# A change to a kernel

A Trainium2 kernel in Tile. Each change is traced through the code before it is run; then its result is given, and at the end why.

## The inputs

From the reference program:

~~~python
D_MODEL = 1024
BATCH = 1
SEQ = 512
DEPTH = 2
N_MIXERS = 4
DN_ALPHA = (2.0 * DEPTH) ** 0.25
DN_BETA = (8.0 * DEPTH) ** -0.25
LN_EPS = 1e-5
GDN_HEADS = 8
GDN_DK = D_MODEL // GDN_HEADS
GDN_DV = D_MODEL // GDN_HEADS
GDN_CONV = 4
GDN_CHUNK = 64
RET_HEADS = 4
RET_DK = D_MODEL // RET_HEADS
RET_DV = 2 * D_MODEL // RET_HEADS
RET_CHUNK = 128
RET_ROPE_BASE = 10000.0
GMLP_CHUNK = 128
GMLP_WIDTH = 2 * D_MODEL
GMLP_GROUPS = 8
SB_HEADS = 16
SB_DH = D_MODEL // SB_HEADS
SB_BLOCK = 128
FFN_HIDDEN = ((8 * D_MODEL // 3 + 255) // 256) * 256
FFN_CONV = 3
F32 = jnp.float32
DEPTH_2 = 1
HG_HEADS = 4
HG_HD = 128
HG_WIDTH = HG_HEADS * HG_HD
HG_CHUNK = 64
NSA_HEADS = 8
NSA_KV_HEADS = 2
NSA_HD = 64
NSA_GROUP = NSA_HEADS // NSA_KV_HEADS
NSA_WIDTH = NSA_HEADS * NSA_HD
NSA_KV_WIDTH = NSA_KV_HEADS * NSA_HD
N_BRANCH = 3
CMP_BLOCK = 32
CMP_STRIDE = 16
CMP_HIDDEN = 256
SLC_BLOCK = 64
SLC_TOPK = 16
SLC_Q_CHUNK = 64
WIN = 512
WIN_Q_BLOCK = 128
ROPE_DIM = NSA_HD // 4
def setup_inputs(seed=0):
    out = dict(first_inputs(seed))
    for name, value in second_inputs(seed + 1).items():
        if name != "x":
            out[name + "_2"] = value
    return out
def setup_inputs(seed=0):
    import zlib
    import numpy as np
    out = dict(_drawn_inputs(seed))
    spreads = {}
    factors = {'cond_b': 8.0,
     'ada_b': 4.429,
     'ffn_conv_b': 8.0,
     'gdn_norm_w': 8.0,
     'norm1_g_2': 6.833,
     'hg_norm_g_2': 22.073,
     'q_norm_g_2': 93.804,
     'k_norm_g_2': 30.593,
     'pe_cmp_2': 200.0,
     'norm2_g_2': 20.198,
     'conv_b_2': 20.775}
    for name, (base, spread) in spreads.items():
        noise = np.random.default_rng([zlib.crc32(name.encode()), seed]).standard_normal(out[name].shape)
        drawn = base * np.exp(spread * noise) if base else spread * noise
        out[name] = __import__('jax').numpy.asarray(drawn.astype(out[name].dtype))
    for name, factor in factors.items():
        out[name] = (out[name] * factor).astype(out[name].dtype)
    return out
~~~

## The kernel

This version passes the check below. Parts that the changes do not touch are left out, as marked.

~~~python
import math
from contextlib import ExitStack
from functools import partial
from itertools import chain, product
import numpy as np
import concourse.bass as bass
import concourse.tile as tile
from concourse import mybir
from concourse._compat import with_exitstack
import concourse._compat as _compat
def _warn_once_fixed(msg, *args, **kwargs):
    kwargs.pop("level", None)
# ... lines 13 to 23 left out
OP = mybir.AluOpType
AX = mybir.AxisListType
PSUM = bass.MemoryType.PSUM
P = 128
T = 512
# ... lines 29 to 105 left out
def kernel_body(ctx: ExitStack, tc: tile.TileContext, a, out: bass.AP):
# ... lines 107 to 125 left out
    V, A, G, PE = [Engine(e) for e in (nc.vector, nc.scalar, nc.gpsimd, nc.tensor)]
# ... lines 127 to 129 left out
    cpool = ctx.enter_context(tc.tile_pool(name="cpool", bufs=1))
    wpool = ctx.enter_context(tc.tile_pool(name="wpool", bufs=1))
    apool = ctx.enter_context(tc.tile_pool(name="apool", bufs=1))
    tpool = ctx.enter_context(tc.tile_pool(name="tpool", bufs=1))
    psum = ctx.enter_context(tc.tile_pool(name="psum", bufs=1, space=PSUM))
# ... lines 135 to 137 left out
    def act(o, i, func, **kw):
        name = SETS.get(func)
        if name is None:
            return A.activation(o, i, func, **kw)
        if table[0] != name:
            load = A.preload_act_table_set(name)
            for u in table[2]:
                nosync(load, u)
            table[:3] = [name, load, []]
        r = A.activation(o, i, func, **kw)
        nosync(r, table[1])
        table[2].append(r)
        return r
    UK = 2
    NA, NZ, NB, NT, NQ, NS = 48, 8, 3, 6, 10, 12
    def at(dt=F32, name="at"):
# ... lines 154 to 159 left out
        return tpool.tile([P, T], F32, name=name, tag="t", bufs=NT)
    def qt(name="qt", dt=F32):
        return tpool.tile([P, P], dt, name=name, tag="q", bufs=NQ)
    def sm(name="sm", n=64):
        return tpool.tile([P, 64], F32, name=name, tag="s", bufs=NS)[:, :n]
    def mmp(name="mm"):
        return psum.tile([P, T], F32, name=name, tag="mm", bufs=4)
    def psp(name="ps"):
        return psum.tile([P, T], F32, name=name, tag="ps", bufs=4)
# ... lines 169 to 187 left out
    mask_u, mask_a, sel_last = cst("mask_u"), cst("mask_a"), cst("sel_last")
    maskr = {}
    ident_r = cpool.tile([P, P], F32R, name="ident_r")
    V.tensor_copy(ident_r, ident)
    for mi, mk in ((0, mask_u), (32, mask_a)):
        maskr[mi] = cpool.tile([P, P], F32R, name="maskr%d" % mi)
        V.tensor_copy(maskr[mi], mk)
    ones = cpool.tile([P, P], F32, name="ones")
    V.memset(ones, 1.0)
    zero1 = cpool.tile([P, 1], F32, name="zero1")
    V.memset(zero1, 0.0)
    keep = cpool.tile([P, T], F32, name="keep")
    V.memset(keep, 1.0)
    V.memset(keep[:, 0:T:P], 0.0)
    def ccol(v, name):
        t_ = cpool.tile([P, 1], F32, name=name)
        V.memset(t_, v)
        return t_
    eps_l = ccol(1e-5 / (ALPHA * ALPHA), "eps_l")
    eps_r = ccol(1e-6, "eps_r")
    for half, src in ((0, vec), (1, vecb)):
        pv = psp("pv")
        for k in range(3):
            PE.transpose(pv[:, k * P:(k + 1) * P], src[:, k * P:(k + 1) * P], ident)
        V.tensor_copy(vecT[:, half * 384:half * 384 + 384], pv[:, :384])
    def col(name, k=0, n=1):
        o = VOFF[name] + k
        return vecT[:, o:o + n]
    ahead = {}
    def wload(src, k0, nk, c0):
        raw = wpool.tile([P, UK, 256], F32, name="wr", tag="wr", bufs=4)[:, :nk]
        SP.dma_start(raw, rows(src[k0 * P:(k0 + nk) * P, c0:c0 + 256]))
        return raw
    def wunit(src, k0, nk, c0):
        raw = ahead.pop((k0, c0)) if (k0, c0) in ahead else wload(src, k0, nk, c0)
        tick()
        return split_unit(raw, nk, 256)
    def split_unit(raw, nk, n):
        hi = wpool.tile([P, UK, 256], F32R, name="wh", tag="wh", bufs=3)[:, :nk, :n]
        lo = wpool.tile([P, UK, 256], F32R, name="wl", tag="wl", bufs=3)[:, :nk, :n]
        r = act(hi, raw, AF.Copy)
        if hold:
            nosync(r, hold[0])
            if len(hold) > 1:
                nosync(V.tensor_sub(lo, raw, hi), hold[1])
            else:
                G.tensor_tensor(lo, raw, hi, op=OP.subtract)
# ... lines 235 to 241 stand in the diff
        us += [u() for u in units[1:]]
        hold[:] = []
        return us
    def mm3(ps, w, h, first, last):
        PE.matmul(ps, w[0], h[0], start=first, stop=False)
        PE.matmul(ps, w[0], h[1], start=False, stop=False)
        pace[1] = PE.matmul(ps, w[1], h[0], start=False, stop=last)
    def skew(jobs):
        for t in range(max(len(j) + u for u, j in enumerate(jobs))):
            for u in range(len(jobs)):
                if 0 <= t - u < len(jobs[u]):
                    jobs[u][t - u]()
            yield
    def dense_fm(*args, **kw):
        for _ in dense_gen(*args, **kw):
            pass
    later = []
    ALL, HALF = slice(0, T), [slice(0, T // 2), slice(T // 2, T)]
    def dense_gen(hs, src, groups, evac, feed=None, split_last=False, late_low=False, mid=None):
        if callable(hs):
            hs = hs()
        kt = len(hs) if feed is None else 8
        def products(k, cells, ts=ALL, own=False):
            h = [x[:, ts] for x in hs[k]]
            start, end = k == 0 and (own or ts.start == 0), k == kt - 1 and (own or ts.stop == T)
            if gn or not late_low:
                for c, (ps, hi, lo) in enumerate(cells):
                    mm3(ps[:, ts], (hi, lo), h, start, end)
                    if mid and not gn:
                        mid(k, c)
                return
            for ps, hi, lo in cells:
                PE.matmul(ps[:, ts], hi, h[0], start=start, stop=False)
                PE.matmul(ps[:, ts], lo, h[0], start=False, stop=False)
            for ps, hi, lo in cells:
                pace[1] = PE.matmul(ps[:, ts], hi, h[1], start=False, stop=end)
        for gn, grp in enumerate(groups):
            pss = []
            apart = split_last and gn == len(groups) - 1
            for g in grp:
                pss.append([(mmp if len(pss) < 2 else psp)() for _ in range(2)])
            if apart:
                pss.append([psp() for _ in range(2)])
            held = []
            for k0 in range(0, kt, UK):
                nk = min(UK, kt - k0)
# ... lines 288 to 293 stand in the diff
                if apart and k0 >= kt - 2 * UK:
                    held += [(k0 + k, us[0][0][:, k], us[0][1][:, k]) for k in range(nk)]
                    continue
                for u, ts in enumerate(HALF if halves or apart else [ALL]):
                    if u and halves:
                        feed(k0, 1)
                        hold[:] = [table[7], table[4]]
                    for k in range(nk):
                        products(k0 + k, [(pss[u if apart else gi][n], hi[:, k, n * P:n * P + P],
                                           lo[:, k, n * P:n * P + P])
                                          for gi, (hi, lo) in enumerate(us) for n in range(2)], ts, apart)
                for x in later:
                    x[0] -= 1
                while later and later[0][0] <= 0:
                    later.pop(0)[1]()
                yield
            if held:
                for u, ts in enumerate(HALF):
                    for n in range(2):
                        for k, hi, lo in held:
                            products(k, [(pss[u][n], hi[:, n * P:n * P + P], lo[:, n * P:n * P + P])], ts, True)
                        while later:
                            later.pop(0)[1]()
                        evac(grp[0][1] * 2 + n, pss[u][n], ts)
                yield
                continue
            for _ in skew([evac(g[1] * 2 + n, pss[gi][n]) or [] for gi, g in enumerate(grp) for n in range(2)]):
                pass
    def dense_tm(hs, src, cols, evac, feed=None):
        kt = len(hs) if feed is None else 8
        ps = [psp("mmt") if feed and i in (1, 2) else mmp("mmt") for i in range(4)]
        for k0 in range(0, kt, UK):
# ... lines 326 to 331 stand in the diff
            for tiles in [[0, 1], [2, 3]] if halves else [range(4)]:
                if halves and tiles[0]:
                    feed(k0, 1)
                    hold[:] = [table[7], table[4]]
                for k, (u, (hi, lo)), i in product(range(k0, k0 + UK), enumerate(us), tiles):
                    ts = slice(i * P, (i + 1) * P)
                    o = ps[i][:, u * 256:u * 256 + 256]
                    hh, hl = hs[k][0][:, ts], hs[k][1][:, ts]
                    PE.matmul(o, hh, hi[:, k - k0], start=k + u == 0, stop=False)
                    PE.matmul(o, hh, lo[:, k - k0], start=False, stop=False)
                    pace[1] = PE.matmul(o, hl, hi[:, k - k0], start=False, stop=k == kt - 1 and u == len(us) - 1)
        for i in range(4):
            for u in range(len(cols)):
                evac[u](i, ps[i][:, u * 256:u * 256 + 256])
    def split(src, pool=None, names=("hh", "hl")):
        pool = pool or (at, at)
        hi, lo = pool[0](F32R, names[0]), pool[1](F32R, names[1])
        act(hi, src, AF.Copy)
        table[5] = V.tensor_sub(lo, src, hi)
        return hi, lo
# ... lines 352 to 358 stand in the diff
    first = []
    def feed_split(hs, k0, src, ca, cb, half=None, inner=None):
        if k0:
            for j in (k0, k0 + 1):
                hs.append(affine_split(src(j), ca(j), cb(j)))
            return
        if half == 0:
            first[:] = [[at(F32R, "hh") for _ in range(2)], [at(F32R, "hl") for _ in range(2)]]
            hs += list(zip(*first))
        ts = HALF[half]
        his, los = [[x[:, ts] for x in f] for f in first]
        f = tt("hf")
        fs = [f[:, t_] for t_ in HALF]
        x0 = src(0, ts)
        table[4] = V.tensor_scalar(his[0], x0, ca(0), cb(0), op0=OP.mult, op1=OP.add)
        table[7] = act(fs[0], x0, AF.Identity, bias=cb(0), scale=ca(0))
        x1 = src(1, ts)
        act(his[1], x1, AF.Identity, bias=cb(1), scale=ca(1))
        V.tensor_sub(los[0], fs[0], his[0])
        if inner:
            inner()
        V.tensor_scalar(fs[1], x1, ca(1), cb(1), op0=OP.mult, op1=OP.add)
        table[3] = V.tensor_sub(los[1], fs[1], his[1])
    def rsqrt_newton(dst, y0, v, eps, tmp):
        V.scalar_tensor_tensor(tmp, y0, -0.5, y0, op0=OP.mult, op1=OP.mult)
        V.scalar_tensor_tensor(tmp, v, eps, tmp, op0=OP.add, op1=OP.mult)
        V.scalar_tensor_tensor(dst, tmp, 1.5, y0, op0=OP.add, op1=OP.mult)
    X = cpool.tile([P, 8, T], F32, name="X")
    ecol = cpool.tile([P, 8], F32, name="ecol")
    e2col = cpool.tile([P, 8], F32, name="e2col")
    act(e2col, col("c_2", 0, 8), AF.Silu)
    mod = [cpool.tile([P, 48], F32, name=f"mod{l}") for l in range(3)]
    def rows_to_cols(ps, nblk, dst, bias, nq=4):
        sb = tt("rowsb")
        act(sb[:, :nblk * P], ps[:, :nblk * P], AF.Copy)
        pt = psp("pt")
        for b in range(nblk):
            PE.transpose(pt[:, b * P:(b + 1) * P], sb[:, b * P:(b + 1) * P], ident)
        V.tensor_tensor(dst.rearrange("p (q b) -> p b q", b=nblk),
                        pt[:, :nblk * P].rearrange("p (b r) -> p b r", b=nblk)[:, :, 0:P:P // nq],
                        bias.rearrange("p (q b) -> p b q", b=nblk), op=OP.add)
    pc = psp("pc")
    for k in range(8):
        if k < 3:
            cw = bt(name="cw")
        elif k < 5:
            cw = wpool.tile([P, 2, T], F32, name="cw", tag="adaw", bufs=2)
# ... lines 406 to 420 left out
    def first_loads(b):
        for k in range(8):
            aws[b, k] = at(name="aw")
            SP.dma_start(aws[b, k].rearrange("p (u n) -> p u n", u=2),
                         a["ada_w"][0, k * P:(k + 1) * P, :2 * D].rearrange("p (u n) -> p u n", u=2)[
                             :, :, b * 256:b * 256 + 256])
    xin = {}
    for b in range(4):
        first_loads(b)
        for i in range(0, 4, 2):
            xin[b, i] = at(name="xin").rearrange("p (i n) -> p i n", i=2)
            SP.dma_start(xin[b, i], a["x"][0, i * P:(i + 2) * P, b * 256:b * 256 + 256].rearrange("(i p) n -> p i n", p=P))
        if b < 2:
            for c0 in (1024, 1280, 1536):
                ahead[2 * b, c0] = wload(a["gdn_w_in"], 2 * b, UK, c0)
    def first_x(b):
        for k in (2 * b, 2 * b + 1):
            px = psp("px")
            for i in range(4):
                r = PE.transpose(px[:, i * P:(i + 1) * P], xin[b, i // 2 * 2][:, i % 2, (k % 2) * P:(k % 2 + 1) * P], ident)
                if b:
                    nosync(r, pace[1])
            act(X[:, k], px, AF.Copy)
        if b:
            acc = aws[b, 0]
            nosync(V.tensor_scalar(acc, acc, ecol[:, 0:1], None, op0=OP.mult), table[3])
            for k in range(1, 8):
                V.scalar_tensor_tensor(acc, aws[b, k], ecol[:, k:k + 1], acc, op0=OP.mult, op1=OP.add)
    def first_sum(b):
        pa = psp("pa")
        for k in range(1 if b else 8):
            for u in range(2):
                PE.matmul(pa[64 * u:64 * u + 64, :256],
                          ones[:, :64] if b else ecol[:, k:k + 1].to_broadcast([P, 64]),
                          aws[b, k][:, u * 256:u * 256 + 256], start=k == 0, stop=b > 0 or k == 7,
                          tile_position=(0, 64 * u))
        aws[b] = tt("rowsb")
        act(aws[b][:, :256], pa[:, :256], AF.Copy)
    def first_rows(b, hs):
        pt = psp("pt")
        for n in range(2):
            PE.transpose(pt[:, n * P:(n + 1) * P], aws[b][:, n * P:(n + 1) * P], ident)
        ms = slice(2 * b, 2 * b + 2)
        m3 = mod[0].rearrange("p (v j) -> p j v", j=8)[:, ms, 0:2]
        b3_ = col("ada_b0", 0, 48).rearrange("p (v j) -> p j v", j=8)[:, ms, 0:2]
        V.tensor_tensor(m3, pt[:, :256].rearrange("p (j r) -> p j r", j=2)[:, :, 0:P:64], b3_, op=OP.add)
        V.tensor_scalar(sc1[:, ms], mod[0][:, 8 + 2 * b:10 + 2 * b], 1.0, None, op0=OP.add)
# ... lines 468 to 474 stand in the diff
                              mybir.DependencyInfo(mybir.DependencyClass.NoSync, mybir.DependencyReason.DATA),
                              reason="pace")
    def ada_jobs(w, e, m, bname, vecs):
        for v in vecs:
            for n in (2 * v, 2 * v + 1):
                acc = []
                for k0 in range(0, 8, 2):
                    jobs.append((w, e, m, bname, n, k0, acc))
    def ada_step():
        if jobs:
            w, e, m, bname, n, k0, acc = jobs[0]
            aw = wpool.tile([P, 2, T], F32, name="adaw", tag="adaw", bufs=2)
            paced(SP.dma_start(aw, rows(w[k0 * P:(k0 + 2) * P, n * T:(n + 1) * T])))
            late.append((jobs.pop(0), aw))
        if len(late) > 1 or (late and not jobs):
            (w, e, m, bname, n, k0, acc), aw = late.pop(0)
            if k0 == 0:
                acc.append(wpool.tile([P, T], F32, name="adacc", tag="adacc", bufs=2))
                paced(V.tensor_scalar(acc[0], aw[:, 0], e[:, 0:1], None, op0=OP.mult))
            else:
# ... lines 495 to 510 stand in the diff
    def ada_finish():
        while jobs or late:
            ada_step()
    def out_x():
        for i in range(4):
            for hf in range(2):
                po = psp("po")
                for k in range(4):
                    PE.transpose(po[:, k * P:(k + 1) * P], X[:, hf * 4 + k, i * P:(i + 1) * P], ident)
                ob = tt("ob")
                if hf:
                    V.tensor_copy(ob, po)
                else:
                    act(ob, po, AF.Copy)
                SP.dma_start(out[0, i * P:(i + 1) * P, hf * T:(hf + 1) * T], ob)
    def plus1(dst, src):
        V.tensor_scalar(dst, src, 1.0, None, op0=OP.add)
    def residual_norm(hs, src, gcol, more=None):
        s1, s2, m0 = tt("s1"), tt("s2"), tt("m0")
        st = {}
        def square(j, ts=ALL):
            if ts.start == 0:
                st[j] = s2 if j == 0 else tt("sq")
            act(st[j][:, ts], X[:, j, ts], AF.Square)
            return st[j]
        def shift():
            pm = psp("pm")
            PE.matmul(pm, ones, s1, start=True, stop=True)
            act(m0, pm, AF.Copy, scale=1.0 / 512)
            for i in range(4, 8):
                G.tensor_tensor(X[:, i], X[:, i], m0, op=OP.subtract)
        def squares(i):
            if i == 0:
                V.scalar_tensor_tensor(s1, m0, -4.0, s1, op0=OP.mult, op1=OP.add)
            paced(V.tensor_sub(X[:, i], X[:, i], m0))
            sq = square(i)
            if more:
                more(i, sq)
            if i:
                V.tensor_add(s2, s2, sq)
        def sums():
            for ts in HALF:
                p = st["p", ts.start] = psp("pst").rearrange("p (a t) -> p a t", a=2)
                PE.matmul(p[:, 0], ones, s1[:, ts], start=True, stop=False)
                PE.matmul(p[:, 1], ones, s2[:, ts], start=False, stop=False)
        def evac(j, ps, ts=ALL):
            if ts.start and j == 6:
                strict[0] = 2
                start(0)
            V.scalar_tensor_tensor(X[:, j, ts], ps[:, ts], gcol[:, j:j + 1], X[:, j, ts], op0=OP.mult, op1=OP.add)
            if j == 1:
                G.tensor_tensor(s1, X[:, 0], X[:, 1], op=OP.add)
            elif j in (2, 3, 4, 5):
                G.tensor_tensor(s1, s1, X[:, j], op=OP.add)
            if j == 3:
                later.append([1, shift])
                for i in range(4):
                    later.append([2 + i, partial(squares, i)])
# ... lines 569 to 573 left out
            if j == 5:
                later.append([2, sums])
            if j > 5:
                p = st["p", ts.start]
                PE.matmul(p[:, 0], ones, X[:, j, ts], start=False, stop=False)
                PE.matmul(p[:, 1], ones, sq[:, ts], start=False, stop=j == 7)
# ... lines 580 to 586 left out
        def start(half):
            ts = HALF[half]
            if not half:
                for t_, n in ((d2, "d2"), (dl, "dl"), (var, "var"), (y0, "y0"), (z, "z")):
                    t_.append(tt(n))
            p = st["p", ts.start]
            act(d2[0][:, ts], p[:, 0], AF.Square, scale=1.0 / D)
            act(dl[0][:, ts], p[:, 0], AF.Copy, scale=1.0 / D)
            V.scalar_tensor_tensor(var[0][:, ts], p[:, 1], 1.0 / D, d2[0][:, ts], op0=OP.mult, op1=OP.subtract)
            act(y0[0][:, ts], var[0][:, ts], AF.Ln, bias=eps_l)
        def sub(eng, j, ts):
            eng.tensor_tensor(X[:, j, ts], X[:, j, ts], dl[0][:, ts], op=OP.subtract)
        def estimate(half):
            ts = HALF[half]
            y, t_ = y0[0][:, ts], d2[0][:, ts]
            r = act(y, y, AF.Exp, scale=-0.5)
            if not half:
                table[6] = r
            sub(V, 0, ts)
            sub(V, 1, ts)
            if not half:
                sub(G, 2, ts)
            if not more:
                G.tensor_tensor(z[0][:, ts], X[:, 0, ts], y, op=OP.mult)
            V.scalar_tensor_tensor(t_, y, -0.5, y, op0=OP.mult, op1=OP.mult)
            V.scalar_tensor_tensor(t_, var[0][:, ts], eps_l, t_, op0=OP.add, op1=OP.mult)
        def improve(half):
            ts = HALF[half]
            y, t_ = y0[0][:, ts], d2[0][:, ts]
            if not more:
                V.scalar_tensor_tensor(X[:, 0, ts], t_, 1.5, z[0][:, ts], op0=OP.add, op1=OP.mult)
        def final(half):
            ts = HALF[half]
            y, t_ = y0[0][:, ts], d2[0][:, ts]
            V.scalar_tensor_tensor(y, t_, 1.5, y, op0=OP.add, op1=OP.mult)
            if not half:
                sub(G, 3, ts)
                return
            for j in (2, 3):
                sub(G, j, ts)
            for j in range(4, 8):
                sub(G, j, ALL)
        dense_fm(hs, src, [[(g * 256, g)] for g in range(4)], evac, split_last=True)
        return (start, estimate, improve, final), y0[0], dl[0]
    def gain_cols(l, s):
        g1 = sm("g1", 8)
        V.tensor_scalar(g1, mod[l][:, s * 8:s * 8 + 8], 1.0 / ALPHA, 1.0 / ALPHA, op0=OP.mult, op1=OP.add)
        return g1
    def after_norm(norm, l, which, ml, sc, sh):
        (start, estimate, improve, final), y0, _ = norm
        o = (2 * l + which) * 8
        g, b = col("ln_g", o, 8), col("ln_b", o, 8)
        ca, cb = sm("ca", 8), sm("cb", 8)
        V.scalar_tensor_tensor(ca, mod[ml][:, sc * 8:sc * 8 + 8], 1.0, g, op0=OP.add, op1=OP.mult)
        V.scalar_tensor_tensor(cb, mod[ml][:, sc * 8:sc * 8 + 8], 1.0, b, op0=OP.add, op1=OP.mult)
# ... lines 642 to 648 stand in the diff
                improve(ts.start > 0)
                return X[:, j, ts]
            if j == 1:
                final(ts.start > 0)
            r = V.tensor_mul(X[:, j, ts], X[:, j, ts], y0[:, ts])
            if j > 1:
                nosync(r, table[4])
            return X[:, j, ts]
        hs = []
        def feed(k0, half=None):
            if k0 == 0:
                strict[0] = 2
                if half:
                    estimate(1)
            feed_split(hs, k0, scaled, lambda j: ca[:, j:j + 1], lambda j: cb[:, j:j + 1], half,
                       None if half else lambda: start(1))
            strict[0] = False
            if k0 == 6:
                affine()
        return hs, feed
    def conv(ps, dst, taps, bias=None):
        K = len(taps)
        if bias is None:
            act(dst, ps, AF.Identity, scale=taps[K - 1])
        else:
            act(dst, ps, AF.Identity, scale=taps[K - 1], bias=bias)
        for s in range(1, K):
            V.scalar_tensor_tensor(dst[:, s:], ps[:, :T - s], taps[K - 1 - s], dst[:, s:],
                                   op0=OP.mult, op1=OP.add)
    def ffn(l, hs, feed, more=None):
        gate = {}
        hid, hidb = {}, {}
        def ev(tag, ps):
            j = tag % 64
            def g0():
                gate[j] = tt("fgate")
                conv(ps, gate[j], [col("ffn_conv_w", l * 66 + t_ * 22 + j) for t_ in range(3)],
                     col("ffn_conv_b", l * 22 + j))
            def u1():
                if 8 <= j < 14:
                    if j % 2 == 0:
                        hidb[0] = bt(F32R, "ulb")
                    hl = hidb[0][:, j % 2]
                else:
                    hl = (zt if j >= 14 else at)(F32R, "ul")
                hid[j] = split(gate[j], (at, lambda *_: hl), ("uh", "ul"))
            if tag < 64:
                return [g0, lambda: act(gate[j], gate[j], AF.Silu)]
# ... lines 697 to 700 left out
        dense_fm(hs, a["ffn_up"][l], groups, ev, feed, late_low=True)
        g2 = gain_cols(l, 5)
        return residual_norm([hid[j] for j in range(22)], a["ffn_down"][l], g2, more)
    def gdn(hs, feed, mid):
# ... lines 705 to 709 left out
        def transposed(src):
            pt = psp("ptr")
            for c in range(4):
                PE.transpose(pt[:, c * P:(c + 1) * P], src[:, c * P:(c + 1) * P], ident)
            return pt
        def ev(tag, ps):
# ... lines 716 to 723 left out
            def s1():
                acc = d = st["a"]
# ... lines 726 to 728 left out
                act(d, acc, AF.Silu)
# ... lines 730 to 742 left out
        dense_fm(hs, w, [[(1024, 0), (1280, 1), (1536, 2)], [(1792, 3)]], ev, feed, mid=mid)
        pab = mmp("pab")
        for k0 in range(0, 8, 4):
            abw = wpool.tile([P, UK, 256], F32, name="wr", tag="wr", bufs=4).rearrange(
                "p a b -> p (a b)").rearrange("p (k n) -> p k n", k=4)
# ... lines 748 to 760 left out
        act(u[:16], pab[:16], AF.Identity, bias=par[:16, 0:1], scale=misc[:16, 0:1])
        V.scalar_tensor_tensor(e1[:16], u[:16], -1.0, u[:16], op0=OP.mult, op1=OP.min)
        act(e1[:16], e1[:16], AF.Exp)
        act(e1[:16], e1[:16], AF.Ln, bias=1.0)
# ... lines 765 to 767 left out
        pab2 = psp("pab2")
# ... lines 769 to 781 left out
        pgl = psp("pgl")
# ... lines 783 to 787 left out
        def l2norm(o):
            ln = sm("lnr", 32)
            act(ln, ssq[:, o:o + 32], AF.Ln, bias=eps_r)
# ... lines 791 to 808 left out
        prt = psp("prt")
# ... lines 810 to 815 left out
        def decayed(h, lhs, rhs, roff, dst):
            pk = psp("pk")
            pr = psp("pr")
# ... lines 819 to 826 left out
            for c in range(4):
                j = h * 4 + c
                cs = slice(c * P, c * P + P)
                act(arg[:, cs], pr[:, cs], AF.Exp, bias=ngc[:, j:j + 1])
# ... lines 831 to 833 left out
        for h in range(8):
# ... lines 835 to 837 left out
            for b in range(4):
# ... lines 839 to 843 left out
                G.memset(u3[bs, :, bs], 0.0)
# ... lines 845 to 850 left out
        for s in range(31):
            n, m = 31 - s, s + 1
            x_ = tmp.rearrange("p a b -> p (a b)")[:, :n * m].rearrange("p (a b) -> p a b", b=m)
            G.tensor_tensor(x_, blk[:, s + 1:, s].unsqueeze(2).to_broadcast([P, n, m]),
                            dv[:, s, :m].unsqueeze(1).to_broadcast([P, n, m]), op=OP.mult)
            G.tensor_tensor(dv[:, s + 1:, :m], dv[:, s + 1:, :m], x_, op=OP.subtract)
# ... lines 857 to 863 left out
        G.memset(dbt, 0.0)
        dbd = [dbt[:, i].rearrange("p (c t) -> p c t", c=4) for i in range(2)]
        VT = {}
        def four(f, lhs, rhs):
            pq = psp("pq")
# ... lines 869 to 907 left out
        def gated_norm(c):
# ... lines 909 to 913 left out
            def n1():
                act(ro, r2, AF.Ln, bias=eps_r)
                act(ro, ro, AF.Exp, scale=-0.5)
# ... lines 917 to 919 left out
            def scaled(h0):
                def f():
                    for h in range(h0, h0 + 2):
                        act(O[c, h], O[c, h], AF.Copy, scale=ro[:, h:h + 1])
# ... lines 924 to 930 left out
            def gated(h):
                def f():
# ... lines 933 to 935 left out
                    if c == 3:
                        res.append(split(zT[h]))
# ... lines 938 to 941 left out
        def step(c, h):
            cs, j, h0 = slice(c * P, c * P + P), h * 4 + c, h // 4 * 4
            d = {}
            def s0():
                if h == h0 and c < 3:
                    pk = psp("pkt")
# ... lines 948 to 957 left out
                p1, p2 = mmp("sc1"), psp("sc2")
# ... lines 959 to 961 left out
                else:
# ... lines 963 to 967 left out
                    act(d["oi"], d["p"][3], AF.Copy, scale=egc[:, j:j + 1])
# ... lines 969 to 993 left out
        for t in range(len(steps) + 2):
# ... lines 995 to 1001 left out
            if t >= 9 and (t - 9) % 8 == 0:
                norms.append(gated_norm((t - 9) // 8))
# ... lines 1004 to 1009 left out
    def retention(hs, feed):
# ... lines 1011 to 1018 left out
        R, held = {}, {}
        def ev_qk(j, ps):
# ... lines 1021 to 1028 left out
            G.tensor_tensor(d1, d1, m2, op=OP.subtract)
            V.tensor_mul(d2, p1, rot[:, 1])
            V.tensor_mul(m4, p2, rot[:, 0])
            G.tensor_tensor(d2, d2, m4, op=OP.add)
# ... lines 1033 to 1036 left out
        dense_fm(hs, w, [order[:2]] + [[o] for o in order[2:]], ev_qk, feed, late_low=True)
        AT = {}
        for h in range(4):
# ... lines 1040 to 1042 left out
            for j in range(4):
                n = T - j * P
                ps = psp("rsc")
# ... lines 1046 to 1067 left out
        for h in range(4):
            o = []
            st, mv, rsd, tm = sm("bst", 24), sm("bmv", 8), sm("brs", 4), sm("btm", 4)
            for i in range(4):
                po = psp("rpo")
# ... lines 1073 to 1078 left out
                o.append(oi)
            act(rsd, mv[:, 1:8:2], AF.Ln, bias=eps_r)
            act(rsd, rsd, AF.Exp, scale=-0.5)
# ... lines 1082 to 1084 left out
            for d in range(4):
                pt = psp("rpt")
# ... lines 1087 to 1090 left out
                res.append(split(g))
        return res
    def rms_split(gname, sc, sh, pr):
        ca = sm("ca", 8)
        V.scalar_tensor_tensor(ca, mod[2][:, sc * 8:sc * 8 + 8], 1.0, col(gname, 0, 8), op0=OP.add, op1=OP.mult)
        var, y0, tm = tt("var"), tt("y0"), tt("tm")
        hs = []
        def row(j, ts=ALL):
            t_ = tt("xr")
            r = V.tensor_mul(t_[:, ts], X[:, j, ts], y0[:, ts])
# ... lines 1101 to 1103 left out
        def feed(k0, half=None):
            if k0 == 0:
                ts = HALF[half]
                act(var[:, ts], pr[half], AF.Copy, scale=1.0 / D)
                act(y0[:, ts], pr[half], AF.Ln, bias=eps_r, scale=1.0 / D)
                table[6] = act(y0[:, ts], y0[:, ts], AF.Exp, scale=-0.5)
                rsqrt_newton(y0[:, ts], y0[:, ts], var[:, ts], eps_r, tm[:, ts])
            feed_split(hs, k0, row, lambda j: ca[:, j:j + 1], lambda j: mod[2][:, sh * 8 + j:sh * 8 + j + 1], half)
        return hs, feed
    def norm_norm():
        g, b = col("ln_g", 24, 8), col("ln_b", 24, 8)
        cs_ = qt("nncols")[:, :64].rearrange("p (a b) -> p a b", a=8)
        g2, gb, b2, ca, gca, bca = [cs_[:, i] for i in range(6)]
# ... lines 1117 to 1120 left out
        for i, x in enumerate((g2, gb, b2)):
            V.tensor_reduce(tot[:, i:i + 1], x, axis=AX.X, op=OP.add)
        pc_ = psp("pnn")
        PE.matmul(pc_[:, :3], ones, tot[:, :3], start=True, stop=True)
# ... lines 1125 to 1131 left out
        def more(j, sq, ts=ALL):
            if j == 4:
                ada_finish()
                V.scalar_tensor_tensor(ca, mod[2][:, 8:16], 1.0, col("norm1_g_2", 0, 8), op0=OP.add, op1=OP.mult)
                V.tensor_mul(gca, ca, g)
                V.tensor_mul(bca, ca, b)
            for i, (x, w) in enumerate(((sq, g2), (X[:, j], b2), (X[:, j], gb))):
                if j == 0:
                    V.tensor_scalar(S[i], x, w[:, :1], None, op0=OP.mult)
                else:
                    V.scalar_tensor_tensor(S[i][:, ts], x[:, ts], w[:, j:j + 1], S[i][:, ts], op0=OP.mult, op1=OP.add)
            if j == 7:
                if ts.start == 0:
                    p.extend([mmp("pn") for _ in range(3)])
                for i in range(3):
                    PE.matmul(p[i][:, ts], ones, S[i][:, ts], start=True, stop=True)
        def finish(stats, y0, dl):
            start, estimate, _, final = stats
            y1, yy = at(name="y1"), at(name="yy")
            hs = []
            def rms(ts):
                u, v, tm, y0_, y1_ = [x[:, ts] for x in (S[0], S[1], S[2], y0, y1)]
                V.tensor_mul(u, p[1][:, ts], dl[:, ts])
                V.tensor_sub(u, p[0][:, ts], u)
                V.tensor_mul(v, u, y0_)
                V.tensor_add(v, v, p[2][:, ts])
                V.scalar_tensor_tensor(v, v, 1.0 / D, y0_, op0=OP.mult, op1=OP.mult)
                act(y1_, v, AF.Ln, bias=sc_[:, 3:4])
                act(y1_, y1_, AF.Exp, scale=-0.5)
                rsqrt_newton(y1_, y1_, v, sc_[:, 3:4], tm)
                V.tensor_mul(yy[:, ts], y0_, y1_)
            def row(j, f, ts):
                c = tt("nc")[:, ts]
                act(c, y1[:, ts], AF.Identity, bias=mod[2][:, j:j + 1], scale=bca[:, j:j + 1])
                V.tensor_mul(f, X[:, j, ts], yy[:, ts])
                V.scalar_tensor_tensor(f, f, gca[:, j:j + 1], c, op0=OP.mult, op1=OP.add)
            def feed(k0, half=None):
                ts = ALL if half is None else HALF[half]
                if k0 == 0:
                    if half:
                        start(1)
                        estimate(1)
                    final(half)
                    rms(ts)
                for j in (k0, k0 + 1):
                    if not half:
                        hs.append((at(F32R, "hh"), at(F32R, "hl")))
                    f = tt("hf")[:, ts]
                    row(j, f, ts)
                    table[7] = act(hs[j][0][:, ts], f, AF.Copy)
                    table[4] = table[5] = V.tensor_sub(hs[j][1][:, ts], f, hs[j][0][:, ts])
# ... lines 1183 to 1189 stand in the diff
        s2 = tt("s2") if squares is not None else None
        sqs = {}
        def evac(j, ps, ts=ALL):
            V.scalar_tensor_tensor(X[:, j, ts], ps[:, ts], mod[2][:, gi * 8 + j:gi * 8 + j + 1], X[:, j, ts],
                                   op0=OP.mult, op1=OP.add)
            if squares is None:
                return
            if ts.start == 0:
                sqs[j] = s2 if j == 0 else tt("sq")
            sq = sqs[j]
            act(sq[:, ts], X[:, j, ts], AF.Square)
            if 0 < j < 6:
                V.tensor_add(s2, s2, sq)
            if j == 5:
                def sums():
                    for t_ in HALF:
                        squares.append(psp("prms")[:, t_])
                        PE.matmul(squares[-1], ones, s2[:, t_], start=True, stop=False)
                later.append([1, sums])
            if j > 5:
                PE.matmul(squares[ts.start > 0], ones, sq[:, ts], start=False, stop=j == 7)
        return dense_gen(hs, src, [[(g * 256, g)] for g in range(4)], evac, split_last=squares is not None)
    def residual2(*args):
        for _ in residual_gen(*args):
            pass
    def ffn2(hs, feed):
        gate, hid, hidb = {}, {}, {}
        def taps(j):
            return [col("conv_w_2", t_ * 44 + j) for t_ in range(3)], col("conv_b_2", j)
        def ev(tag, ps):
            j = tag % 64
            acc = tt("facc")
            def g1():
                gate[j] = acc
                act(acc, acc, AF.Silu)
            def u2():
                if 8 <= j < 14:
                    if j % 2 == 0:
                        hidb[0] = bt(F32R, "ulb")
                    hl = hidb[0][:, j % 2]
                else:
                    hl = (zt if j >= 14 else at)(F32R, "ul")
                hid[j] = split(gate[j], (at, lambda *_: hl), ("uh", "ul"))
            if tag < 64:
                return [lambda: conv(ps, acc, *taps(j)), g1]
            return [lambda: conv(ps, acc, *taps(22 + j)),
                    lambda: G.tensor_tensor(gate[j], gate[j], acc, op=OP.mult), u2]
        groups = [[(0, 0), (FF, 32)]]
        for g in range(1, 11):
            groups += [[(g * 256, g)], [(FF + g * 256, 32 + g)]]
        dense_fm(hs, a["w_up_2"][0], groups, ev, feed, late_low=True)
# ... lines 1241 to 1252 left out
        V.tensor_scalar(rn, rn, magic, None, op0=OP.subtract)
# ... lines 1254 to 1259 left out
        V.tensor_scalar(rn, rc, math.pi, None, op0=OP.is_gt)
# ... lines 1261 to 1270 left out
        V.tensor_scalar(gq, gq, 0.125, None, op0=OP.mult)
# ... lines 1272 to 1274 left out
        paced(V.tensor_tensor(ltm, l0, l1, op=OP.max))
# ... lines 1276 to 1285 left out
    def mixer2(hs, feed):
# ... lines 1287 to 1291 left out
        def ev_h(tag, ps):
            kind, h = tag // 8, tag % 8
            if kind == 0:
# ... lines 1295 to 1300 left out
                def s1():
                    act(e, e, AF.Ln, bias=1.0)
                    V.scalar_tensor_tensor(e, z, 0.0, e, op0=OP.min, op1=OP.subtract)
                    V.tensor_sub(hk[h], e, z)
                def s2():
                    act(hk[h], hk[h], AF.Exp, bias=lnolb[:, h:h + 1])
                    act(e, e, AF.Exp)
                def s3():
                    act(e, e, AF.Ln, bias=lb[:, h:h + 1], scale=olb[:, h:h + 1])
# ... lines 1310 to 1321 left out
        def ev_kv(br):
            def f(i, ps):
# ... lines 1324 to 1332 left out
                if br == 2:
                    sq = tt("nsq")
                    G.tensor_tensor(sq[:, :384], K[i][:, :384], K[i][:, :384], op=OP.mult)
                    V.tensor_reduce(ssk[:, i * 6:i * 6 + 6], sq[:, :384].rearrange("p (n d) -> p n d", d=64),
                                    axis=AX.X, op=OP.add)
            return f
        def ev_q(hf):
            def f(i, ps):
# ... lines 1341 to 1343 left out
                if hf == 1:
                    sq = tt("nsq")
                    G.tensor_tensor(sq, Q[i], Q[i], op=OP.mult)
                    V.tensor_reduce(ssq_[:, i * 8:i * 8 + 8], sq.rearrange("p (n d) -> p n d", d=64),
                                    axis=AX.X, op=OP.add)
            return f
        def nsa_norm(ss, r_):
            n = ss.shape[1]
            V.tensor_scalar(ss, ss, 1.0 / 64, None, op0=OP.mult)
            act(r_, ss, AF.Ln, bias=eps_r)
            act(r_, r_, AF.Exp, scale=-0.5)
            rsqrt_newton(r_, r_, ss, eps_r, sm("ntm", n))
        def rope(x3, n, i):
            cb = rc[:, i, :].unsqueeze(1).to_broadcast([P, n, 8])
            sb = rs[:, i, :].unsqueeze(1).to_broadcast([P, n, 8])
            ts = [sm("rp%d" % u)[:, :n * 8].rearrange("p (n d) -> p n d", d=8) for u in range(4)]
            V.tensor_tensor(ts[0], x3[:, :, 0:8], cb, op=OP.mult)
            V.tensor_tensor(ts[1], x3[:, :, 8:16], sb, op=OP.mult)
            V.tensor_tensor(ts[2], x3[:, :, 8:16], cb, op=OP.mult)
# ... lines 1363 to 1365 left out
        dense_tm(hs, w, [2560, 2816], [ev_kv(0), ev_kv(1)], feed)
# ... lines 1367 to 1371 left out
            gw = wpool.tile([P, UK, 256], F32, name="wr", tag="wr", bufs=4).rearrange(
                "p a b -> p (a b)").rearrange("p (k n) -> p k n", k=4)
# ... lines 1374 to 1384 left out
        act(ge[:32], ge[:32], AF.Ln, bias=1.0)
        V.scalar_tensor_tensor(ge[:32], gz[:32], 0.0, ge[:32], op0=OP.min, op1=OP.subtract)
        act(ge[:32], ge[:32], AF.Exp)
        pgt = psp("pgt")
# ... lines 1389 to 1402 left out
        for kv in range(2):
            yts.append(at(name="ycmp"))
        for i in range(4):
# ... lines 1406 to 1416 left out
            pc_ = psp("pcmp")
# ... lines 1418 to 1433 left out
            for src, dst in ((kh, KT1), (kl, KT2)):
                pk = psp("pkt")
                for n in range(4):
                    PE.transpose(pk[:, n * P:(n + 1) * P], src[:, n * P:(n + 1) * P], ident)
# ... lines 1438 to 1447 left out
        for i in range(4):
# ... lines 1449 to 1452 left out
            for g in range(2):
# ... lines 1454 to 1458 left out
                pq = psp("pqT")
# ... lines 1460 to 1474 left out
        def compress():
# ... lines 1476 to 1486 left out
            pw = psp("pw1")
            for k0 in range(0, 16, 2):
                raw = []
                for kv in range(2):
                    raw.append(wpool.tile([P, UK, 256], F32, name="wr", tag="wr", bufs=4))
# ... lines 1492 to 1500 left out
            ph = psp("pch")
# ... lines 1502 to 1506 left out
            for kv in range(2):
                w2.append(wpool.tile([P, UK, 256], F32, name="wr", tag="wr", bufs=4)[:, :, :128].rearrange(
# ... lines 1509 to 1512 left out
            pk2, pv2 = psp("pk2"), psp("pv2")
# ... lines 1514 to 1529 left out
        def hgrn_head(h):
# ... lines 1531 to 1535 left out
            def job(l):
# ... lines 1537 to 1539 left out
                def s0():
                    x = d[l] = tt("hx")
                    b2 = b.rearrange("p (n w) -> p n w", w=2 * m)
                    (G if l in POOL_SUB else V).tensor_tensor(
                        x.rearrange("p (n w) -> p n w", w=2 * m), b2,
                        b2[:, :, m - 1:m].to_broadcast([P, T // (2 * m), 2 * m]), op=OP.subtract)
                def s1():
                    xv, = views(d[l])
                    act(xv[:, :, 1, :], xv[:, :, 1, :], AF.Exp)
                    act(xv[:, :, 0, :], xv[:, :, 0, :], AF.Exp, scale=-1.0)
                def s2():
                    xv, qv, kv = views(d[l], q, k)
                    V.tensor_tensor(xv[:, :, 1, :], xv[:, :, 1, :], qv[:, :, 1, :], op=OP.mult)
                    G.tensor_tensor(xv[:, :, 0, :], xv[:, :, 0, :], kv[:, :, 0, :], op=OP.mult)
# ... lines 1554 to 1563 left out
            def state():
                def s0():
                    d["AT"] = at(name="hAT")
                    G.memset(d["AT"], 0.0)
# ... lines 1568 to 1574 left out
                def s2():
                    V.tensor_mul(d["ke"], d["ke"], k)
                    G.tensor_tensor(d["qe"], d["qe"], q, op=OP.mult)
# ... lines 1578 to 1595 left out
            def out():
# ... lines 1597 to 1613 left out
                def o3():
                    act(r_, ss, AF.Ln, bias=eps_r)
                    act(r_, r_, AF.Exp, scale=-0.5)
                def o4():
                    rsqrt_newton(r_, r_, ss, eps_r, tm)
                def o5():
                    for c in range(4):
                        cs = slice(c * P, c * P + P)
                        act(d["o"][:, cs], d["o"][:, cs], AF.Copy, scale=r_[:, c:c + 1])
# ... lines 1623 to 1630 left out
                def o8():
                    G.tensor_tensor(hout[h][1], hg[h], hout[h][0], op=OP.subtract)
# ... lines 1633 to 1653 left out
        for m_ in mxs:
            G.memset(m_, 0.0)
# ... lines 1656 to 1659 left out
        def score_stream():
            for turn, (g, i) in enumerate(turns):
# ... lines 1662 to 1668 left out
                for r0 in range(0, 4, w):
                    for br in range(2):
# ... lines 1671 to 1677 left out
                        if last:
                            V.tensor_reduce(*last, axis=AX.X, op=OP.max, negate=True)
# ... lines 1680 to 1689 left out
                V.tensor_reduce(*last, axis=AX.X, op=OP.max, negate=True)
                yield
                V.tensor_reduce(nm[:, :, 0], p3, axis=AX.X, op=OP.max, negate=True)
# ... lines 1693 to 1703 left out
        def items():
            for g, i in turns:
                den = {}
                def setup(g=g, i=i, den=den):
                    if i % 2 == 0:
                        oac[g, i // 2] = at(name="oac").rearrange("p (i r d) -> p i r d", i=2, r=4)
                    den["acc"] = oac[g, i // 2][:, i % 2]
# ... lines 1711 to 1714 left out
        def item(g, i, b, j, den, setup):
# ... lines 1716 to 1718 left out
            def s0():
# ... lines 1720 to 1722 left out
                ps = psp("nst")
# ... lines 1724 to 1738 left out
            def s1():
                if j == 0:
                    den["po"] = psp("npo")[:, :260].rearrange("p (r d) -> p r d", r=4)
# ... lines 1742 to 1750 left out
            def s2():
                po, acc, t_ = d["po"], den["acc"], den["t"]
# ... lines 1753 to 1755 left out
                if b == 0:
                    for r in range(4):
                        act(acc[:, r], po[:, r, :64], AF.Copy, scale=t_[:, r, b:b + 1])
# ... lines 1759 to 1761 left out
            def s3():
                if b:
                    G.tensor_tensor(den["acc"], den["acc"], d["x"], op=OP.add)
            return [s0, s1, s2, s3] if last else [s0, s1]
        def gather(g):
            for kt in range(2):
# ... lines 1768 to 1774 left out
                nout.append((hi, lo))
# ... lines 1776 to 1806 left out
    def feed(k0):
# ... lines 1808 to 1821 left out
    hs = gdn(hs, feed, mid)
# ... lines 1823 to 1825 left out
    pace[0] = 3
# ... lines 1827 to 1838 left out
    pace[0] = 2
# ... lines 1840 to 1848 left out
def build(inputs):
# ... lines 1850 to 1854 left out
    for name, k in VEC:
        v = np.asarray(inputs["ada_b"])[int(name[-1])] if name in ("ada_b0", "ada_b1") else np.asarray(inputs[name])
        parts.append(v.reshape(k, P))
    parts.append(np.zeros((VROWS - sum(k for _, k in VEC), P), np.float32))
# ... lines 1859 to 1873 left out
~~~

## The check

Each version is built for the chip and then run in the instruction-level simulator with its race detector on. The run must end, and the outputs must be finite and agree with the reference within bounds. A version can fail by a data race, a semaphore race, a deadlock, NaN or inf, wrong values, a read of memory that it has not written, or a refusal by the build. The simulator fills memory that was never written with NaN and refuses most reads of bytes that still belong to an earlier tile. Tile gives a tile its slot at its first write; tiles of one tag take their slots in the order in which the code first writes them, while other ready work may be reordered; a deadlock over slots is found when the kernel is built.

## Change 1, to the kernel above

~~~diff
--- before.py
+++ after.py
@@ -235,7 +235,7 @@
         else:
             V.tensor_sub(lo, raw, hi)
         return hi, lo
-    hold = []
+    hold, quiet = [], [False]
     def first_units(units):
         us = [units[0]()]
         hold[:] = [table[6]]
@@ -288,6 +288,7 @@
                 halves = late_low and gn == 0 and k0 == 0
                 if len(hs) <= k0:
                     feed(*[k0, 0][:1 + halves])
+                quiet[0] = apart or (late_low and gn == 0)
                 units = [partial(wunit, src, k0, nk, g[0]) for g in grp]
                 us = first_units(units) if halves else [u() for u in units]
                 hold[:] = []
@@ -326,6 +327,7 @@
             halves = len(hs) == k0 == 0
             if len(hs) <= k0:
                 feed(*[k0, 0][:1 + halves])
+            quiet[0] = bool(feed)
             units = [partial(wunit, src, k0, UK, c0) for c0 in cols]
             us = first_units(units) if halves else [u() for u in units]
             hold[:] = []
@@ -352,7 +354,7 @@
     def affine_split(src, ca, cb):
         hi, lo = at(F32R, "hh"), at(F32R, "hl")
         f = tt("hf")
-        V.tensor_scalar(f, src, ca, cb, op0=OP.mult, op1=OP.add)
+        act(f, src, AF.Identity, bias=cb, scale=ca)
         act(hi, src, AF.Identity, bias=cb, scale=ca)
         table[3] = V.tensor_sub(lo, f, hi)
         return hi, lo
@@ -468,7 +470,7 @@
         for k in (2 * b, 2 * b + 1):
             hs.append(affine_split(X[:, k], sc1[:, k:k + 1], mod[0][:, k:k + 1]))
     sc1 = sm("sc1", 8)
-    jobs, late, adps, cnt, pace = [], [], {}, [0], [1, None]
+    jobs, late, done, cnt, pace = [], [], [], [0], [1, None]
     def paced(ins):
         if pace[1] is not None:
             tc.add_manual_dep(ins.ins, pace[1].ins.name,
@@ -495,16 +497,17 @@
                 V.scalar_tensor_tensor(acc[0], aw[:, 0], e[:, k0:k0 + 1], acc[0], op0=OP.mult, op1=OP.add)
             V.scalar_tensor_tensor(acc[0], aw[:, 1], e[:, k0 + 1:k0 + 2], acc[0], op0=OP.mult, op1=OP.add)
             if k0 == 6:
-                q, v = n % 2, n // 2
-                if q == 0:
-                    adps[0] = psp("pad")
-                ps = adps[0]
-                for b in range(4):
-                    PE.matmul(ps[:, 4 * q + b:4 * q + b + 1], acc[0][:, b * P:(b + 1) * P], ones[:, :1],
-                              start=True, stop=True)
-                if q == 1:
+                done.append(acc[0])
+                if n % 2:
+                    v, ps = n // 2, psp("pad")
+                    for j in range(8):
+                        PE.matmul(ps[:, j:j + 1], done[j // 4][:, j % 4 * P:j % 4 * P + P], ones[:, :1], start=True,
+                                  stop=True)
                     V.tensor_tensor(m[:, v * 8:(v + 1) * 8], ps[:, :8], col(bname, v * 8, 8), op=OP.add)
+                    done.clear()
     def tick():
+        if quiet[0]:
+            return
         cnt[0] += 1
         if cnt[0] % pace[0] == 0:
             ada_step()
@@ -642,7 +645,7 @@
         V.tensor_add(cb, cb, mod[ml][:, sh * 8:sh * 8 + 8])
         def affine():
             for j in range(8):
-                r = act(X[:, j], X[:, j], AF.Identity, bias=b[:, j:j + 1], scale=g[:, j:j + 1])
+                r = G.tensor_scalar(X[:, j], X[:, j], g[:, j:j + 1], b[:, j:j + 1], op0=OP.mult, op1=OP.add)
                 nosync(r, table[3])
         def scaled(j, ts=ALL):
             if j == 0:
@@ -1183,7 +1186,7 @@
                 if k0 == 6:
                     for j in range(8):
                         nosync(G.tensor_tensor(X[:, j], X[:, j], y0, op=OP.mult), table[5])
-                        act(X[:, j], X[:, j], AF.Identity, bias=b[:, j:j + 1], scale=g[:, j:j + 1])
+                        G.tensor_scalar(X[:, j], X[:, j], g[:, j:j + 1], b[:, j:j + 1], op0=OP.mult, op1=OP.add)
             return hs, feed
         return more, finish
     def residual_gen(hs, src, gi, squares=None):
~~~

### Trace

1. Hunks in order.
 - H1: `hold, quiet = [], [False]` adds a Python flag.
 - H2: `dense_gen` sets `quiet[0] = apart or (late_low and gn == 0)` before its weight units.
 - H3: `dense_tm` sets `quiet[0] = bool(feed)`.
 - H4: in `affine_split`, `f` (tag "t") is written by ScalarE instead of VectorE.
 - H5: list `done` replaces dict `adps`.
 - H6: `ada_step` keeps two "adacc" tiles (bufs=2) and issues all eight column matmuls into one "pad" bank (tag "ps", bufs=4) at odd `n`; `tick` returns early when quiet.
 - H7: `affine` runs on GpSimd via `G.tensor_scalar`, on `X[:, j]`.
 - H8: the same in `norm_norm.finish`.

2. H1 naming. Is `quiet` bound before use? It is assigned beside `hold`. `tick` and the dense functions only index it, so they close over that list. `split_unit` still finds `hold`, and no printed line reuses `quiet`. Closed.

3. H6 columns. Before, `n = 2v` wrote columns `4*0+b` from `acc[:, b*P:(b+1)*P]`, and `n = 2v+1` wrote columns 4 to 7. Now j=0 reads `done[0][:, 0:128]`, j=3 reads `done[0][:, 384:512]`, j=4 reads `done[1][:, 0:128]` and j=7 reads `done[1][:, 384:512]`. The column indices match. Does `done` always hold exactly the even and then the odd tile? `ada_jobs` emits `for n in (2 * v, 2 * v + 1)` with four k0 each, and both `jobs` and `late` are popped from the front. The append happens only at `k0 == 6`, and `done.clear()` follows each odd `n`. So the pair is always (2v, 2v+1).

4. H6 PSUM flags. Eight matmuls with `start=True` go to one bank. The Trainium skill's page on PSUM says such a matmul clears the written bits of the bank but not its data. No column here is accumulated by a second matmul, so columns 0 to 6 keep their values when column 7 is written. The VectorE add reads `ps[:, :8]`, all eight columns written. Tile orders it after the matmuls.

5. H6 slots: can "adacc" with two slots deadlock? For v=2, n=4 takes slot 0 at its k0=0 and n=5 takes slot 1. At n=5, k0=6 the eight matmuls read both. The first write of n=6 needs slot 0, which is free after j=3, and that matmul precedes it in the code. n=7 needs slot 1, free after j=7. No third live tile exists at any time. The matmuls need one "ps" slot, taken at their own first write. The old code held that bank from the even `n` to the odd one, so the hold is now shorter. `adaw` (2 slots) follows `late`, at most two entries, as before. The pace edges point to an earlier matmul in the code, so they make no backward edge. No cycle appears.

6. H2/H3/H6: fewer ticks. Could a column of `mod` be read before its `ada_step` has run? This would be a read of unwritten memory, so the ticks are counted. The calls of `ada_jobs` and the main sequence are left out, so the order mod[0] vecs 2 to 5, then mod[1] (48 jobs), then mod[2] is an assumption: 32, 48, 48 jobs.
 - `gdn`: `dense_fm(hs, w, [[(1024, 0), (1280, 1), (1536, 2)], [(1792, 3)]], ev, feed, mid=mid)` has no `late_low` and no `split_last`, so 12+4 = 16 ticks remain, at `pace` 1 (`[1, None]`).
 - Its residual has four groups of four k0; the last is apart, leaving 12 ticks of 16.
 - Vec 2 of mod[0] needs 8 jobs plus one lag step: 9, within the 16 if its jobs are queued before those ticks.
 - `after_norm` with vecs 3 and 4 needs 25 steps; 16+12 = 28 if pace 1 still holds there.

7. Later needs, taking the slower pace 3. FF = 2816, so ffn up has 22 units times 4 = 88 ticks. The first group, if it has two units as `ffn2` has one, takes 8, leaving 80, about 26 steps, total about 54. Vec 5 of mod[0] needs 33. Ffn down has 4 groups of 11 k0 (kt = 22), the last quiet, so 33 ticks, 11 steps, total about 65. mod[1] vecs 0 and 1 need 49. Vec 2 of mod[1] needs 57. Retention adds its unquieted groups before vecs 3 and 4 are needed at 73. The margin is kept at each count that can be formed. mod[2] is settled by `ada_finish()` in `more` at `j == 4`, which drains `jobs` and `late` by calling `ada_step` directly and ignores `quiet`.

8. Does `quiet` stay set where it must not? After an apart group it is True, until the next dense loop assigns it again at its first k0. A late_low pass ends with gn > 0, which sets it False. `dense_tm` with `feed` appears in `mixer2`, after `ada_finish`. Interleaved generators assign it just before their own units. The calls around `pace[0] = 3` are left out, so the 28 against 25 count rests on its place among them. No printed line contradicts it.

9. H4. `act(f, src, AF.Identity, bias=cb, scale=ca)` computes scale*in+bias in fp32, the same formula as the VectorE op. The ScalarE page of the Trainium skill gives it as one fused multiply-add with a single rounding. `hi` is the same expression rounded to F32R, so `lo = f - hi` stays the residue. `ca` and `cb` are [P,1] SBUF columns, already used as such for `hi`. `f` is first written where it was before, so tag "t" keeps its order. Identity is already routed through `act` there, so any table edge is of a kind `hi` already carries; all edges point backwards. `table[3]` is still the VectorE subtract. Tile waits for both ScalarE writes before it.

10. H7 legality. `G.tensor_scalar(X[:, j], X[:, j], g[:, j:j + 1], b[:, j:j + 1], ...)`: all operands are SBUF fp32 (`X` and `vecT` views), so the rule that GpSimd cannot touch PSUM is met. Scalar order is multiply by `g`, then add `b`, equal to scale=g, bias=b. `nosync(r, table[3])` hangs a GpSimd instruction on an earlier VectorE subtract, the shape already used in `norm_norm` with `table[5]`. `affine()` runs at k0 == 6, after `feed_split` consumed `scaled(6)` and `scaled(7)`, so every `X[:, j]` has its multiply before it in the code. The readers of the pre-affine X, now including the ScalarE write of `f`, come earlier too; Tile makes the in-place write wait for them.

11. H8. The GpSimd multiply by `y0` is followed by a GpSimd in-place affine on the same `X[:, j]`. The GPSIMD page warns that consecutive Pool instructions are no barrier between cores. Here each partition is written and read by the same core, since both cover partitions 0 to 127 with identical rows, and Tile tracks this read-after-write anyway. Later evacuations read X after it through Tile's dependencies. The shared SBUF port with VectorE can only delay.

12. Weighing. The riskiest consequence is the reduced tick count feeding `mod`. It is closed by the counts in steps 6 and 7 and by `ada_finish()` for mod[2], with the calls around `pace[0] = 3` unseen. The riskiest new access is the held even "adacc" tile, closed by `done.clear()` and the two-slot count of step 5. No race, slot cycle or illegal operand was found, so the forecast is a pass.

Verdict before the run: it passes the check (chance of passing: 86 in 100).

### Result

The version passed the check.

## Why change 1 passed

A near version deadlocked:

~~~text
DeadlockException: Deadlock detected!
Tile pst_10938 (needed by I-10939, InstMatmult from kernel.py::116) is waiting for a slot of tag 'ps' of pool 'psum' (bufs=4); all of that tag's slots are held by pad_10822, ps_10873, ps_10874, pst_10935.
Tile wr_11393 (needed by I-11394, InstDMACopy from kernel.py::219) is waiting for a slot of tag 'wr' (without tag= or offset=, a tile's tag is its name) of pool 'wpool' (bufs=4); all of that tag's slots are held by wr_11247, wr_11337, wr_11343, wr_11387.
[cut]
~~~

From that version to this one:

~~~diff
--- before.py
+++ after.py
@@ -471,5 +471,5 @@
             hs.append(affine_split(X[:, k], sc1[:, k:k + 1], mod[0][:, k:k + 1]))
     sc1 = sm("sc1", 8)
-    jobs, late, adps, cnt, pace = [], [], {}, [0], [1, None]
+    jobs, late, done, cnt, pace = [], [], [], [0], [1, None]
     def paced(ins):
         if pace[1] is not None:
@@ -498,13 +498,12 @@
             V.scalar_tensor_tensor(acc[0], aw[:, 1], e[:, k0 + 1:k0 + 2], acc[0], op0=OP.mult, op1=OP.add)
             if k0 == 6:
-                q, v = n % 2, n // 2
-                if q == 0:
-                    adps[0] = psp("pad")
-                ps = adps[0]
-                for b in range(4):
-                    PE.matmul(ps[:, 4 * q + b:4 * q + b + 1], acc[0][:, b * P:(b + 1) * P], ones[:, :1],
-                              start=True, stop=True)
-                if q == 1:
+                done.append(acc[0])
+                if n % 2:
+                    v, ps = n // 2, psp("pad")
+                    for j in range(8):
+                        PE.matmul(ps[:, j:j + 1], done[j // 4][:, j % 4 * P:j % 4 * P + P], ones[:, :1], start=True,
+                                  stop=True)
                     V.tensor_tensor(m[:, v * 8:(v + 1) * 8], ps[:, :8], col(bname, v * 8, 8), op=OP.add)
+                    done.clear()
     def tick():
         if quiet[0]:
~~~

The easiest place to break is the four-slot tag "ps" in the quiet last group of `residual_norm`. With `apart` true, the group takes two banks by `pss.append([psp() for _ in range(2)])`, and `sums` takes one "pst" bank per half: 2 + 2 = 4, every slot. All four are live together, since `evac` accumulates into the "pst" banks while the second-half "ps" banks still wait to be emptied. A "pad" bank open then makes five.

`quiet[0] = apart or ...` stops `tick` for that group. In the near version the even `n` took the bank (`if q == 0: adps[0] = psp("pad")`) and only the odd `n` finished it. When quiet fell between them, the bank stayed held and no `tick` could run an `ada_step` before the next group that is not quiet. The message shows this: `pst_10938` waits while `pad_10822`, `ps_10873`, `ps_10874` and `pst_10935` hold the tag. The "wr" wait is likely downstream.

Here `done.append(acc[0])` carries the even half in SBUF, and `v, ps = n // 2, psp("pad")`, eight matmuls and the VectorE add stand in one `ada_step`, so no "pad" bank spans a quiet stretch. "adacc" is first written only in `ada_step` and has the two slots that the pair needs. The rule, four slots and a release after the last use, comes from code and message.

On a chip. No chip run of this version is shown, and a pass in the simulator leaves that open.

The trace in hindsight. The forecast was right. Step 5 decided it: "The old code held that bank from the even `n` to the odd one, so the hold is now shorter" names the line that matters. It never joined this to H2's quiet groups or added up "ps" there: 2 apart banks plus 2 "pst" fill the 4 slots, so an open "pad" would be a fifth. That hold was the near version's deadlock, passed over as an incidental gain.

Steps 6 and 7 rest on left-out calls of `ada_jobs` and on the unseen calls around `pace[0] = 3`. The pass settles for this run that no column of `mod` was read too early and that the GpSimd `tensor_scalar` forms build.

To carry over. When a change suppresses the periodic calls of a side job, check whether that job keeps a PSUM slot from one call to the next, and add it to the banks the main code holds at once during the suppressed stretch.
